# A change to a kernel

A Trainium2 kernel in raw Bass. Each change is traced through the code before it is run; then its result is given, and at the end why.

## The inputs

From the reference program:

~~~python
D_MODEL = 1024
BATCH = 1
SEQ = 1024
DEPTH = 1
DEC_BATCH = 8
DEC_SEQ = 8
PAST_LEN = 8192
PAGE_SIZE = 128
N_META = 16
H_A = 4
DK_A = 128
DV_A = 128
D_QK_A = H_A * DK_A
D_A = H_A * DV_A
D_QKV_A = 2 * D_QK_A + D_A
CONV_A = 4
H_B = 8
P_B = 64
D_B = H_B * P_B
G_B = 2
N_B = 128
D_XBC = D_B + 2 * G_B * N_B
CONV_B = 4
D_C = 512
CONV_C = 3
D_MIX = D_A + D_B + D_C
CHUNK = 64
PROJ_SPLITS = (D_QKV_A, D_A, H_A, H_A, D_XBC, D_B, H_B, D_C, D_C, D_C)
D_PROJ = D_QKV_A + D_A + 2 * H_A + D_XBC + D_B + H_B + 3 * D_C
N_EGROUPS = 4
EXP_PER_GROUP = 4
N_EXPERTS = N_EGROUPS * EXP_PER_GROUP
TOP_K = 2
D_FF_E = 256
EPS = 1e-6
kernel_name = "hymba_gdn_ssd_shortconv_hmoe_step"
~~~

The reference program's inputs, by name, type and shape:

~~~text
x_prompt: float32 [1, 1024, 1024]
x_sample: float32 [8, 8, 1024]
state_gdn: float32 [1, 8, 4, 128, 128]
state_gdn_conv: float32 [1, 8, 3, 1536]
state_ssd: float32 [1, 8, 8, 64, 128]
state_ssd_conv: float32 [1, 8, 3, 1024]
state_sconv: float32 [1, 8, 2, 512]
meta_tokens: float32 [16, 1024]
norm1_w: float32 [1, 1024]
w_in: float32 [1, 1024, 5136]
conv_a_w: float32 [1, 4, 1536]
a_log_a: float32 [1, 4]
dt_bias_a: float32 [1, 4]
onorm_a_w: float32 [1, 128]
conv_b_w: float32 [1, 4, 1024]
conv_b_b: float32 [1, 1024]
a_log_b: float32 [1, 8]
dt_bias_b: float32 [1, 8]
d_skip_b: float32 [1, 8]
onorm_b_w: float32 [1, 512]
conv_c_w: float32 [1, 3, 512]
w_out: float32 [1, 1536, 1024]
norm2_w: float32 [1, 1024]
w_router_g: float32 [1, 1024, 4]
w_router_e: float32 [1, 1024, 16]
w_gate: float32 [1, 16, 1024, 256]
w_up: float32 [1, 16, 1024, 256]
w_down: float32 [1, 16, 256, 1024]
final_norm_w: float32 [1024]
~~~

## The kernel

This version passes the check below. Parts that the changes do not touch are left out, as marked.

~~~python
from contextlib import ExitStack
import numpy as np
import concourse.bass as bass
from concourse import mybir
F32 = mybir.dt.float32
F32R = mybir.dt.float32r
ALU = mybir.AluOpType
ACT = mybir.ActivationFunctionType
AX = mybir.AxisListType
P = 128
D = 1024
KD = D // P
N_META, SEQ = 16, 1024
TP = N_META + SEQ
NSEQ, LSEQ = 8, 8
TS = NSEQ * LSEQ
T = TP + TS
NT, TW = 3, T // 3
HA, DK = 4, 128
HB, PB, GB, NB = 8, 64, 2, 128
CH = 104
# ... lines 22 to 30 left out
NE, NG, EPG, FF, TOPK = 16, 4, 4, 256, 2
NMIX = 12
# ... lines 33 to 35 left out
ROW_G = 32
# ... lines 37 to 46 left out
    def sb(self, name, shape, dt=F32):
        return self.stack.enter_context(self.nc.sbuf_tensor(name, shape, dt))
# ... lines 49 to 64 left out
        self.io, self.hn, self.g_dram = io, hn, g_dram
# ... lines 66 to 94 left out
        gr, rows_a, step = self.gr, self.rows_a, self.act_step
# ... lines 96 to 557 left out
    def __init__(self, m, name, names, before=()):
        self.sem, self.names, self.n, self.before = m.sem(name), names, len(names), list(before)
# ... lines 560 to 564 left out
def bc(col, n):
    return col.unsqueeze(2).to_broadcast([col.shape[0], col.shape[1], n])
R_G, R_SSD, R_Q, R_K, R_B, NROWS = 0, 4, 12, 16, 20, 24
class Columns:
# ... lines 569 to 572 left out
    def of(self, c, n=CH):
        a, b = self.a[0:n, c], self.b[0:n, c]
        return dict(ssd=a[:, 1, HA:NR], sub=a[:, 2, 0:HA], add=a[:, 3, 0:HA], dt=b[:, 1, HA:NR],
                    kd=self.er[0:n, c, 0:HA], xd=self.xd[0:n, c], root=self.root[0:n, c])
# ... lines 577 to 585 left out
def recurrence_phase(nc, io, qkv, x, bcs, rows, columns, ahead, g_dram, masks, xbc_dram):
    L, HP, HPG = CH, HA // 2, HB // GB
    queries, keys, values = qkv
    rows_a, rows_b, rows_c = rows
    with ExitStack() as stack:
# ... lines 591 to 594 left out
        decayed = m.sem("rc_decayed")
# ... lines 596 to 600 left out
        def sb(name, shape):
            return m.sb("rc_" + name, shape)
        heads = [L, HA, L]
        CB = 4
# ... lines 605 to 607 left out
        gb, eb = sb("gb", [L, NROWS - R_SSD, L]), sb("eb", [P, R_B, L])
        dec_t, dec = sb("dect", [L, R_B - R_SSD, L]), sb("dec", [L, 2 * HA, L])
        kd, vb, rhs, drhs = (sb(n, [L, HA, DK]) for n in ("kd", "vb", "rhs", "drhs"))
        M16, mt, lm = sb("m16", heads), sb("mt", heads), sb("lm", heads)
        m2, m2t, m4, m4t, m8 = (sb(n, heads) for n in ("m2", "m2t", "m4", "m4t", "m8"))
        r0, r1, r2, r3 = (sb(n, heads) for n in ("r0", "r1", "r2", "r3"))
        y, yt, y2, y2t, y4 = m2, m2t, m4, m4t, m8
        vv, z1, z2 = r0, r1, r2
        qkt, qg, kg = sb("qkt", heads), sb("qg", [P, HA, L]), sb("kg", [P, HA, L])
        w, S, S1 = sb("w", [L, HA, DK]), sb("s", [P, HA, DK]), sb("s1", [P, HA, DK])
        bt, xdt, xdd = sb("bt", [L, GB, NB]), sb("xdt", [L, HB, PB]), sb("xdd", [L, HB, PB])
        cbt, egs, yst = sb("cbt", [L, HB, L]), sb("egs", [P, 4, L]), sb("yst", [P, 4, L])
        SS, SS1, skip = sb("ss", [P, HB, PB]), sb("ss1", [P, HB, PB]), sb("skip", [P, 4])
        ps = m.ps("rc_ps", [P, 8, 512])
        bank = [ps[:, i, :] for i in range(8)]
        X, Y, Z = (5, 0), (6, 1), (7, 2)
        K, V, KK, QK = bank[1], bank[2], bank[3], bank[4]
        def sq_(b, n=HP):
            return b[0:L, 0:n * L].rearrange("p (h t) -> p h t", h=n)
        def wide(b, n=HP):
            return b[0:L, 0:n * DK].rearrange("p (h t) -> p h t", h=n)
        def tall(b):
            return b[:, 0:HP * L].rearrange("p (h t) -> p h t", h=HP)
        kk_ps = sq_(KK, HA)
        xt_ps = KK[0:L, :].rearrange("p (h t) -> p h t", t=PB)
        cb_ps = QK[0:L, 0:GB * L].rearrange("p (g t) -> p g t", g=GB)
# ... lines 634 to 636 left out
        full, ident, neg_t, neg = masks[:, 0, :], masks[0:L, 0, 0:L], masks[0:L, 1, 0:L], masks[0:L, 2, 0:L]
# ... lines 638 to 647 left out
        def waiter(eng):
            def wait(steps, c, name):
                if c >= 0:
                    eng.wait_ge(steps.sem, steps.at(c, name))
            return wait
        block = stack.enter_context(nc.Block())
        @block.sync
        def _(sp):
# ... lines 656 to 664 left out
            def load_eb(c):
# ... lines 666 to 668 left out
                cut = slice(c * CH, (c + 1) * CH)
# ... lines 670 to 675 left out
            sp.dma_start(skip[:], io["d_skip"]).then_inc(const_loaded, 16)
            load_gs(0)
            sp.wait_ge(rows_done, 5)
            sp.dma_start(g_dram[R_K:R_B], rows_a[96:96 + HA, :]).then_inc(rows_sent, 16)
            sp.dma_start(g_dram[R_B:], rows_a[64:64 + HA, :]).then_inc(rows_sent, 16)
            sp.dma_start(g_dram[R_Q:R_K], rows_b[96:96 + HA, :]).then_inc(rows_sent, 16)
# ... lines 682 to 684 left out
            for c in range(1, NCH):
# ... lines 686 to 688 left out
                if c == 3:
                    sp.dma_start(ahead.gb[:], g_dram[:, TP:T].partition_broadcast(P)).then_inc(ahead.gb_loaded, 16)
            wait(v, NCH - 1, "s1")
            sp.dma_start(io["new_gdn_p"], S[:]).then_inc(moved, 16)
            sp.dma_start(io["new_ssd_p"], SS[:]).then_inc(moved, 16)
            sp.wait_ge(moved, 32)
        @block.gpsimd
        def _(pool):
            wait = waiter(pool)
            def gdn_tables(c):
                col = columns.of(c)
                wait(v, c - 1, "lm")
                wait(v, c - 1, "qkt")
                pool.wait_ge(gg_loaded, 16 * (c + 1))
                pool.tensor_tensor(dec_q, gb_q, bc(col["sub"], L), ALU.subtract).then_inc(q.sem, 1)
                pool.tensor_tensor(dec_k, gb_k, bc(col["sub"], L), ALU.subtract).then_inc(q.sem, 1)
# ... lines 705 to 708 left out
                pool.tensor_tensor(dec_16, bc(col["add"], L), gb_b, ALU.subtract).then_inc(q.sem, 1)
# ... lines 710 to 712 left out
            def ssd_tables(c):
                wait(v, c - 1, "cbt")
                pool.wait_ge(gs_loaded, 16 * (c + 1))
                pool.tensor_tensor(dec_s, gb_s, bc(columns.of(c)["ssd"], L), ALU.subtract).then_inc(q.sem, 1)
                wait(q, c, "s")
                pool.tensor_tensor(dec_s, dec_s, over(neg_t, HB), ALU.add).then_inc(q.sem, 1)
            pool.wait_ge(dve_set, 12)
            pool.wait_ge(cols_done, 1)
            def decay(c):
                wait(a, c, "eb_g")
                wait(v, c - 1, "s1")
                wait(v, c - 1, "ss")
                pool.tensor_tensor(S1[:], S[:], eb[:, R_G:R_SSD, L - 1:L].to_broadcast([P, HA, DK]), ALU.mult
                                   ).then_inc(decayed, 1)
                pool.tensor_tensor(SS1[:], SS[:], eb[:, R_SSD:R_Q, L - 1:L].to_broadcast([P, HB, PB]), ALU.mult
                                   ).then_inc(decayed, 1)
# ... lines 729 to 737 left out
        def _(act):
            wait = waiter(act)
            def copy(dst, src):
                act.copy(dst, src).then_inc(a.sem, 1)
# ... lines 742 to 744 left out
            def exp(dst):
                act.activation(dst, dst, ACT.Exp).then_inc(a.sem, 1)
# ... lines 747 to 759 left out
            def scaled(dst, src, col):
                for h in range(HA):
                    ins = act.activation(dst[:, h, :], src[:, h, :], ACT.Copy, scale=col[:, h:h + 1])
                ins.then_inc(a.sem, 1)
            act.wait_ge(dve_set, 12)
            for c in range(NCH + 1):
                n = CH if c < NCH else TS
                act.wait_ge(turned, c + 1)
                at = bank[c % CB][0:n, :].rearrange("p (r c) -> p r c", c=32)
                act.copy(columns.a[0:n, c], at[:, 0:4, 0:NR])
                act.copy(columns.b[0:n, c], at[:, 5:10:4, 0:NR]).then_inc(cols_done, 1)
# ... lines 771 to 778 left out
            for c in range(NCH):
                col = columns.of(c)
# ... lines 781 to 816 left out
        def _(dve):
            wait = waiter(dve)
            def tt_(dst, x, z, op):
                dve.tensor_tensor(dst, x, z, op).then_inc(v.sem, 1)
# ... lines 821 to 827 left out
            dve.memset(eps[:], DK * EPS).then_inc(dve_set, 1)
            dve.memset(S[:], 0.0).then_inc(dve_set, 1)
            dve.memset(SS[:], 0.0).then_inc(dve_set, 1)
# ... lines 831 to 849 left out
            for c in range(NCH):
                col = columns.of(c)
# ... lines 852 to 854 left out
                def take(name, dst, bank_of, g, view=sq_):
                    wait(p, c, f"{name}{g}")
                    dve.tensor_copy(dst[:, pair(g), :], view(bank[bank_of[g]])).then_inc(v.sem, 1)
# ... lines 858 to 861 left out
                wait(p, c, "kk")
# ... lines 863 to 870 left out
                wait(p, c, "qk")
# ... lines 872 to 877 left out
                wait(p, c, "xt")
# ... lines 879 to 886 left out
                for g in range(GB):
                    hs = slice(g * HPG, (g + 1) * HPG)
                    ins = dve.tensor_tensor(cbt[:, hs, :], cb_ps[:, g:g + 1, :].to_broadcast([L, HPG, L]),
                                            dec_s[:, hs, :], ALU.mult)
                ins.then_inc(v.sem, 1)
                wait(p, c, "ks")
                wait(a, c, "vb")
# ... lines 894 to 898 left out
                wait(p, c, "sy_state")
                wait(a, c, "egs")
                tt_(yst[:], ys_ps, egs[:], ALU.mult)
                wait(p, c, "sy")
                for n in range(4):
                    xn = x[:, n:n + 1, c * CH:(c + 1) * CH]
                    ins = dve.scalar_tensor_tensor(xn, xn, skip[:, n:n + 1], sy_ps[:, n:n + 1, :], ALU.mult, ALU.add)
                ins.then_inc(v.sem, 1)
                wait(v, c, "sy")
# ... lines 908 to 910 left out
                wait(p, c, "sds")
                dve.wait_ge(decayed, 2 * c + 2)
# ... lines 913 to 917 left out
                for g in range(2):
                    wait(p, c, f"ds{g}")
# ... lines 920 to 922 left out
        def _(pe):
            wait = waiter(pe)
# ... lines 925 to 928 left out
            def turn(dst, src, n):
                for h in range(n):
                    mm = pe.transpose(dst[:, h, :], src[:, h, :], full)
                mm.then_inc(p.sem, 1)
            def prod(b, lhs, rhs_, g, view=sq_):
                products(view(bank[b]), lhs, rhs_, range(g * HP, (g + 1) * HP)).then_inc(p.sem, 1)
# ... lines 935 to 947 left out
            for c in range(NCH):
# ... lines 949 to 955 left out
                products(sq_(QK, HA), kc, qc, all_heads).then_inc(p.sem, 1)
                for g, (b, bt_) in enumerate(((Y[0], Z[0]), (X[1], X[0]))):
                    wait(v, c, f"mt{g}")
# ... lines 959 to 973 left out
                wait(v, c, "qkt")
                for g in range(GB):
                    pe.transpose(bt_ps[:, g, :], bcc[:, g, :], full)
                for g in range(GB):
                    mm = pe.matmul(cb_ps[:, g, :], bcc[:, g, :], bcc[:, GB + g, :], start=True, stop=True)
                mm.then_inc(p.sem, 1)
                for g in range(2):
                    wait(a, c, f"m4_{g}")
                    wait(v, c, f"r1_{g}")
                    prod(Y[g], m4t, m4, g)
                    prod(Z[g], m4, r1, g)
                wait(v, c, "kg")
                wait(a, c, "m8_1")
                products(wide(K, HA), kg, S, all_heads).then_inc(p.sem, 1)
                for g in range(2):
                    wait(v, c, f"r2_{g}")
                    prod(X[g], m8, r2, g)
                for g in range(2):
                    wait(v, c, f"r3_{g}")
                    prod(Z[g], r3, lm, g)
                    prod(X[g], lm, r3, g)
                for n in range(4):
                    mm = pe.matmul(ys_ps[:, n, :], SS[:, 2 * n:2 * n + 2, :].rearrange("p h t -> p (h t)"),
                                   bcc[:, GB + n // 2, :], start=True, stop=True)
                mm.then_inc(p.sem, 1)
                wait(v, c, "cbt")
                for h in range(HB):
                    half = slice((h % 2) * PB, (h % 2 + 1) * PB)
                    mm = pe.matmul(sy_ps[half, h // 2, :], xdt[:, h, :], cbt[:, h, :], start=True, stop=True)
                mm.then_inc(p.sem, 1)
                W = HPG * PB
                wait(a, c, "bt")
                for g in range(GB):
                    mm = pe.matmul(QK[:, g * W:(g + 1) * W], bt[:, g, :],
                                   xdd[:, g * HPG:(g + 1) * HPG, :].rearrange("p h t -> p (h t)"), start=True, stop=True)
                mm.then_inc(p.sem, 1)
                for g in range(2):
                    wait(a, c, f"y{g}")
                    wait(v, c, f"yt{g}")
                    wait(v, c, ("sy_state", "rhs")[g])
                    prod(Y[g], yt, y, g)
                    prod(Z[g], y, yt, g)
                wait(v, c, "sy")
                products(wide(KK, HA), r3, rhs, all_heads).then_inc(p.sem, 1)
                for g in range(2):
                    wait(a, c, f"y2t{g}")
                    wait(v, c, f"vv{g}")
                    prod(Y[g], y2t, y2, g)
                    prod(X[g], y2, vv, g)
                for g in range(2):
                    wait(a, c, f"y4_{g}")
                    wait(v, c, f"z1_{g}")
                    prod(Z[g], y4, z1, g)
                o = [tall(bank[X[g]]) for g in range(2)]
                wait(v, c, "qg")
                for h in range(HA):
                    pe.matmul(o[h // HP][:, h % HP, :], S[:, h, :], qg[:, h, :], start=(h % HP == 0), stop=False)
                wait(a, c, "rhs")
                for g in range(2):
                    wait(v, c, f"z2_{g}")
                    prod(Y[g], z2, drhs, g, wide)
                turn(wide(V, HA), tokens(values, min(c + 1, NCH - 1)), HA)
                for g in range(2):
                    wait(v, c, f"w{g}")
                    for h in range(g * HP, (g + 1) * HP):
                        mm = pe.matmul(o[g][:, h % HP, :], w[:, h, :], qkt[:, h, :], start=False, stop=(h % HP == HP - 1))
                    mm.then_inc(p.sem, 1)
                    if g == 0:
# ... lines 1042 to 1060 stand in the diff
        m = Memory(nc, stack)
        p, v, a = Steps(m, "ds_pe", SAM_PE), Steps(m, "ds_dve", SAM_DVE), Steps(m, "ds_act", SAM_ACT)
        q = Steps(m, "ds_pool", SAM_POOL)
        gb, gb_loaded = ahead.gb, ahead.gb_loaded
        state_moved, sstate_moved = m.sem("ds_state"), m.sem("ds_sstate")
        skip_loaded, neg_set = m.sem("ds_skipl"), m.sem("ds_neg")
# ... lines 1067 to 1086 stand in the diff
            return bank[i][0:L, 0:HA * L].rearrange("p (h t) -> p h t", h=HA)
        def wide(i):
            return bank[i][0:L, :].rearrange("p (h t) -> p h t", h=HA)
        def tall(i):
# ... lines 1091 to 1103 stand in the diff
        @block.sync
        def _(sp):
# ... lines 1106 to 1127 stand in the diff
            def copy(dst, src):
                act.copy(dst, src).then_inc(a.sem, 1)
            def exp(dst, src):
                act.activation(dst, src, ACT.Exp).then_inc(a.sem, 1)
            wait(v, "neg_b")
            exp(dec[:], dec[:])
            act.wait_ge(gb_loaded, 16)
# ... lines 1135 to 1162 stand in the diff
            tt_(dec[:], dec[:], over(neg, HA), ALU.add)
            tt_(dec_k, gb[0:L, R_K:R_B], bc(col["sub"], L), ALU.subtract)
# ... lines 1165 to 1177 stand in the diff
            wait(a, "dec_t")
            dve.scalar_tensor_tensor(mt[:], sq_(3), -1.0, dec_k, ALU.mult, ALU.mult).then_inc(v.sem, 1)
            wait(v, "mt")
            tt_(r0[:], mt[:], over(ident, HA), ALU.add)
            wait(p, "v")
# ... lines 1183 to 1192 stand in the diff
            wait(p, "cb")
            for g in range(GB):
                hs = slice(g * HPG, (g + 1) * HPG)
# ... lines 1196 to 1263 stand in the diff
            def each(dst, lhs, rhs_):
                for h in range(HA):
                    mm = pe.matmul(dst[:, h, :], lhs(h), rhs_(h), start=True, stop=True)
                mm.then_inc(p.sem, 1)
            def prod(dst, lhs, rhs_):
# ... lines 1269 to 1353 stand in the diff
SPARES = 4
NTILE = -(-T // P)
NL = NG + NE
MIX_ORDER = ((0, 0), (1, 0), (0, 1))
U32, I32 = mybir.dt.uint32, mybir.dt.int32
def in_turn(i):
    return (i % NG) * EPG + i // NG
def tile_rows(t):
    return min(P, T - t * P)
def mix_phase(nc, io, q, x, z_dram, yc_dram, masks, ones, lg, h2_dram, x2_dram):
    LAND = 3
    with ExitStack() as stack:
        m = Memory(nc, stack)
        w_r = [m.sb(f"o_w{i}", [P, KD, NMIX, P], F32R) for i in ("hi", "lo")]
        mixed = [m.sb(f"o_mix{i}", [P, 2, NMIX, P], F32R) for i in ("hi", "lo")]
        land = m.sb("o_land", [P, LAND, NMIX * P])
        mix, z, xt = m.sb("o_mix", [P, NMIX, P]), m.sb("o_z", [P, 8, P]), m.sb("o_xt", [P, KD, P])
        sq, h2t, w2r = m.sb("o_sq", [P, 8, P]), m.sb("o_h2t", [P, KD, P]), m.sb("o_w2r", [P, D])
        wr, ow, yw = m.sb("o_wr", [P, KD, NL]), m.sb("o_ow", [P, 1]), m.sb("o_yw", [P, 4])
        eps, rs = m.sb("o_eps", [P, 1]), m.sb("o_rs", [P, NTILE, 1])
        rows_of = land[:].rearrange("p a c -> p (a c)")
        x2, h2 = rows_of[:, 0:D], [rows_of[:, (1 + b) * D:(2 + b) * D] for b in range(2)]
        ps_x = m.ps("o_psx", [P, 2, 2, 512])
        ps_a, ps_b, ps_h = m.ps("o_psa", [P, 512]), m.ps("o_psb", [P, 512]), m.ps("o_psh", [P, 2, 512])
        w_loaded = [m.sem(f"o_w{b}") for b in range(LAND)]
        z_loaded, yc_loaded, xt_loaded, consts = m.sem("o_zl"), m.sem("o_ycl"), m.sem("o_xtl"), m.sem("o_consts")
# ... lines 1380 to 1388 left out
        def cols(t):
            return slice(t * P, t * P + tile_rows(t))
        @block.sync
        def _(sp):
# ... lines 1393 to 1403 left out
            def load_xt(t):
                sp.dma_start(xt[:, :, 0:tile_rows(t)], io["xT"][:, :, cols(t)]).then_inc(xt_loaded, 16)
# ... lines 1406 to 1425 left out
        def _(pool):
            for t in range(NTILE):
# ... lines 1428 to 1430 left out
                if t == 0:
                    for i in range(SPARES):
                        pool.dma_start(x2_dram[T + i * P:T + (i + 1) * P, :], x2).then_inc(x2_sent, 16)
# ... lines 1434 to 1439 left out
        def _(act):
# ... lines 1441 to 1450 left out
            def roots(t):
# ... lines 1452 to 1454 left out
                act.activation(sq[:, 0:4, 0:n], ps_a[:, 0:4 * n].rearrange("p (h t) -> p h t", h=4), ACT.Sqrt,
                               scale=1.0 / DK, bias=eps[:]).then_inc(rooted, 1)
                act.wait_ge(summed, 2 * t + 2)
                act.activation(sq[:, 4:6, 0:n], ps_b[:, 0:2 * n].rearrange("p (h t) -> p h t", h=2), ACT.Sqrt,
                               scale=0.5 / DK, bias=eps[:]).then_inc(rooted, 1)
# ... lines 1460 to 1466 left out
            def norm(t):
# ... lines 1468 to 1471 left out
                act.copy(x2[0:n].rearrange("p (h c) -> p h c", h=2), ps_x[0:n, t % 2]).then_inc(x2_taken, 1)
# ... lines 1473 to 1478 left out
            def turn(t):
                n = tile_rows(t)
                act.wait_ge(turned, 2 * t + 1)
                act.copy(h2t[:, :, 0:n], ps_h[:, :, 0:4 * n].rearrange("p h (k c) -> p h k c", k=4)
                         if n == P else ps_h[:, :, :].rearrange("p h (k c) -> p h k c", k=4)[:, :, :, 0:n]
                         ).then_inc(h2t_done, 1)
# ... lines 1485 to 1504 left out
        def _(dve):
# ... lines 1506 to 1518 left out
            def scale(t):
# ... lines 1520 to 1531 left out
                for j in range(4):
                    ins = dve.scalar_tensor_tensor(mix[:, 4 + j, 0:n], mix[:, 4 + j, 0:n], yw[:, j:j + 1],
                                                   sq[:, 4 + j // 2, 0:n], ALU.mult, ALU.mult)
                ins.then_inc(scaled, 1)
# ... lines 1536 to 1578 left out
        def _(pe):
# ... lines 1580 to 1611 left out
            def turn(t):
                n = tile_rows(t)
                pe.wait_ge(h2_done, t + 1)
                if t:
                    pe.wait_ge(h2t_done, t)
                for k in range(KD):
                    mm = pe.transpose(ps_h[:, k // 4, (k % 4) * P:(k % 4) * P + n], h2[t % 2][0:n, k * P:(k + 1) * P],
                                      masks[0:n, 0, 0:n])
                mm.then_inc(turned, 1)
# ... lines 1621 to 1653 left out
def expert_phase(nc, io, ex, lg, idx_in, idx_out, slot_w, tab, masks, ones, h2_dram, x2_dram):
    R, YB, IN_FLIGHT = NBLK, 3, 3
    NT9, NK = NTILE, TOPK * NTILE
    with ExitStack() as stack:
# ... lines 1658 to 1662 left out
        at = [m.sb(f"e_at{i}", [P, 2, 2, P], F32R) for i in ("hi", "lo")]
# ... lines 1664 to 1672 left out
        flat = win[:].rearrange("p a k f -> p (a k f)")
# ... lines 1674 to 1677 left out
        def sb(name, *shape, dt=F32):
            return m.sb("r_" + name, [P, *shape], dt)
        mx, e, s, pt, eq, hot = (sb("mx", NT9, 1), sb("e", NT9, NG), sb("s", NT9, 1), sb("pt", NT9, 1),
                                 sb("eq", NT9, NG), sb("hot", NT9, NG))
        prod, ls = sb("prod", NT9, NG, EPG), sb("ls", NT9, EPG)
        hots, vals = [sb(f"hot{k}", NT9, EPG) for k in range(2)], [sb(f"v{k}", NT9, 1) for k in range(2)]
        both, sel = sb("both", TOPK, NT9, NE), sb("sel", NT9, NE)
        tok_i, tok, valid = sb("toki", NT9, dt=I32), sb("tok", NT9), sb("valid", NT9, 1)
        lane_i, lane, step_i, step = sb("lanei", P, dt=I32), sb("lane", P), sb("stepi", NBLK + 1, dt=I32), sb("step", NBLK + 1)
        upto, restart, counts = sb("upto", P), sb("restart", NE, NT9), sb("counts", NE, NT9)
        incl, gt, n_blocks, ended, base = (sb("incl", NE, NT9), sb("gt", NE, NT9), sb("nblk", NE), sb("ended", NE),
                                           sb("base", NE))
# ... lines 1690 to 1712 left out
        def _(sp):
# ... lines 1714 to 1750 left out
        def _(pool):
# ... lines 1752 to 1765 left out
            for i in range(1, NE - 1, 2):
                ins = pool.memset(alt[:, i:i + 1], -1.0)
# ... lines 1768 to 1784 left out
        def _(pe):
# ... lines 1786 to 1940 left out
            def wide(ap, n):
                return ap.to_broadcast([P, NT9, n])
# ... lines 1943 to 2104 left out
        masks = m.sb("masks", [P, 7, P])
# ... lines 2106 to 2117 left out
                bcs = mi.sb("bcs", [P, 4, T])
# ... lines 2119 to 2143 left out
        np.eye(P, dtype=np.float32),
# ... lines 2145 to 2159 left out
    at = {}
# ... lines 2161 to 2163 left out
        at[name] = w[:, start:start + n]
# ... lines 2165 to 2180 left out
    io = {
        "xT": tokens.T.reshape(KD, P, T).transpose(1, 0, 2),
        "masks": mask_constants(),
        "norm1_w": columns(f("norm1_w")[0]), "norm2_w": columns(f("norm2_w")[0]),
        "w_gates": gates.reshape(KD, P, P).transpose(1, 0, 2), "gate_bias": bias, "gate_alog": alog,
        "w_in": stationary(blocks, NCONV + NZ + 3 * NC),
# ... lines 2187 to 2209 left out
    io = {n: nc.dram_tensor("in_" + n, a.shape, F32, kind="ExternalInput").ap() for n, a in arrays.items()}
# ... lines 2211 to 2226 left out
~~~

## The check

Each version is built for the chip and then run in the instruction-level simulator with its race detector on. The run must end, and the outputs must be finite and agree with the reference within bounds. A version can fail by a data race, a semaphore race, a deadlock, NaN or inf, wrong values, a read of memory that it has not written, or a refusal by the build. The simulator fills memory that was never written with NaN and refuses most reads of bytes that still belong to an earlier tile.

## Change 1, to the kernel above

~~~diff
--- before.py
+++ after.py
@@ -1042,19 +1042,18 @@
                         wait(v, c, "ss")
                     products((KK, QK)[g][:, 0:HP * DK].rearrange("p (h t) -> p h t", h=HP), kd, w,
                              range(g * HP, (g + 1) * HP)).then_inc(p.sem, 1)
-SAM_PE = ["kk", "k", "v", "qk", "m2", "m2t", "bt", "xt", "cb", "ks_state", "m4", "r1", "ks", "o_state", "r2",
-          "w", "sy_state", "sy", "o"] + [f"ds{h}" for h in range(HA)] + ["sds0_0", "sds0_1", "sds1_0", "sds1_1"]
-SAM_DVE = ["sub_b", "neg_b", "sub_k", "sub_q", "sub_s", "neg_k", "neg_qs", "kg", "qg", "m", "mt", "r0", "vb", "qkt",
-           "kd", "m2t", "xdt", "xdd", "cbt", "cs", "r1", "rhs", "r2"] + [f"decayed{h}" for h in range(HA)] + ["w"] + [
-           f"spread{h}" for h in range(HA)] + ["sspread0", "ss_decayed", "o", "sy_skip", "sy"] + [
-           f"s{h}" for h in range(HA)] + ["sspread1_0", "sspread1_1", "ss0_0", "ss0_1", "ss1_0", "ss1_1"]
-SAM_ACT = ["dec", "eb", "dec_t", "m2", "bt", "ks_state", "m4", "o_state", "sy_state"]
-SAM_POOL = ["k_st", "v_st", "b_st", "x_st"]
+SAM_PE = ["kk", "k", "v", "qk", "m2", "m2t", "xt", "bt", "cb", "m4", "r1", "states", "r2", "sy", "sy_state", "w", "o",
+          "y", "sds0_0", "sds1_0", "sds0_1", "sds1_1"] + [f"ds{h}" for h in range(HA)]
+SAM_DVE = ["sub_b", "neg_b", "sub_k", "sub_q", "sub_s", "neg_k", "neg_qs"] + [f"fan{h}" for h in range(HA)] + [
+           "m", "mt", "r0", "vb", "qkt", "c_fan", "m2t", "kd", "xdt", "xdd", "cbt", "r1", "sspread", "rhs", "r2", "yst", "w"] + [
+           f"spread{h}" for h in range(HA)] + ["ss0_0", "ss1_0", "ss0_1", "ss1_1", "o", "sy"] + [f"s{h}" for h in range(HA)]
+SAM_ACT = ["dec", "eb", "dec_t", "egt0", "egt1", "m2", "bt", "m4", "o_state"]
+SAM_POOL = ["clear", "clear_c"] + [f"decayed{h}" for h in range(HA)] + ["ss_decayed0", "ss_decayed1"]
 class Ahead:
     def __init__(self, m):
         self.gb, self.gb_loaded = m.sb("ds_gb", [P, NROWS, TS]), m.sem("ds_gb")
 def sampled_phase(nc, io, qkv, x, bcs, columns, ahead, masks):
-    L, HPG = TS, HB // GB
+    L, HPG, HALF = TS, HB // GB, NSEQ // 2
     queries, keys, values = qkv
     W = HPG * PB
     with ExitStack() as stack:
@@ -1067,20 +1066,20 @@
         def sb(name, shape):
             return m.sb("ds_" + name, shape)
         heads = [L, HA, L]
-        kst, vst, bst, xst = sb("kst", [P, HA, L]), sb("vst", [P, HA, L]), sb("bst", [P, GB, L]), sb("xst", [P, 4, L])
         eb = sb("eb", [P, R_B, L])
         dec_t, dec, neg_k = sb("dect", [L, R_B - R_SSD, L]), sb("dec", heads), sb("negk", [L, L])
-        kg, kd, vb = sb("kg", [P, HA, L]), sb("kd", [L, HA, DK]), sb("vb", [L, HA, DK])
-        qkt, qg = sb("qkt", heads), sb("qg", [P, HA, L])
+        kd, vb = sb("kd", [L, HA, DK]), sb("vb", [L, HA, DK])
+        qkt = sb("qkt", heads)
         M, mt, r0, r1 = (sb(x, heads) for x in ("m", "mt", "r0", "r1"))
         m2, m2t = sb("m2", heads), sb("m2t", heads)
         m4, r2, rhs, w = M, m2t, vb, vb
-        S, spread = sb("s", [P, NSEQ, HA, DK]), sb("spread", [L, HA, NSEQ, DK])
-        kst2, yst = sb("kst2", [P, HA, L]), sb("yst", [P, HA, L])
-        ost = kst2
+        S, SS = sb("s", [P, NSEQ, HA, DK]), sb("ss", [P, NSEQ, HB, PB])
+        fan, c_fan = sb("fan", [P, HA * NSEQ * P + 2 * L]), sb("cfan", [P, GB * NSEQ * L + L])
+        spread = fan[0:L, 0:HA * HALF * DK].rearrange("p (h b t) -> p h b t", h=HA, b=HALF)
+        sspread, seq_in_half = sb("sspread", [L, GB, HALF, W]), sb("seqin", [L, HALF])
+        ost, yst, egt = sb("ost", [P, HA, DK]), sb("yst", [P, HPG, PB]), sb("egt", [P, HPG])
         bt, xdt, xdd = sb("bt", [L, GB, NB]), sb("xdt", [L, HB, PB]), sb("xdd", [L, HB, PB])
-        cbt, cs, skip = sb("cbt", [L, HB, L]), sb("cs", [P, HB, L]), sb("skip", [P, 4])
-        SS, sspread = sb("ss", [P, NSEQ, HB, PB]), sb("sspread", [L, NSEQ, W])
+        cbt, skip = sb("cbt", [L, HB, L]), sb("skip", [P, 4])
         bank = [m.ps(f"ds_ps{i}", [P, 512]) for i in range(8)]
         col = columns.of(NCH, TS)
         def sq_(i):
@@ -1091,13 +1090,21 @@
             return bank[i][:, 0:HA * L].rearrange("p (h t) -> p h t", h=HA)
         xt_ps = bank[2][0:L, :].rearrange("p (h t) -> p h t", t=PB)
         cb_ps = bank[3][0:L, 0:GB * L].rearrange("p (g t) -> p g t", g=GB)
+        states_ps = bank[0][:].rearrange("p (h t) -> p h t", h=HA)
+        sy_state_ps = bank[1][:, 0:W].rearrange("p (h t) -> p h t", h=HPG)
         full, ident, neg_t, neg = masks[:, 0, :], masks[0:L, 0, 0:L], masks[0:L, 4, 0:L], masks[0:L, 5, 0:L]
-        seq_of = masks[0:TS, 6, 0:NSEQ].unsqueeze(2)
         dec_s, dec_q, dec_k = dec_t[:, 0:HB], dec_t[:, HB:HB + HA], dec_t[:, HB + HA:]
+        SDS, DS = (((4, 6), (0, 5)), ((1, 7), (4, 6))), ((0, 5), (1, 7), (2, 3), (4, 6))
+        halves = [slice(i * HALF * LSEQ, (i + 1) * HALF * LSEQ) for i in range(2)]
         def over(mask, n):
             return mask.unsqueeze(1).to_broadcast([L, n, L])
         def sampled(ap):
             return ap[..., TP:T]
+        def by_seq(ap):
+            return ap.rearrange("p (b t) -> p b t", t=LSEQ)
+        def fanned(ap, base, window):
+            step = window + LSEQ
+            return ap[:, base:base + NSEQ * step].rearrange("p (b s) -> p b s", s=step)[:, :, 0:LSEQ]
         def waiter(eng):
             return lambda steps, name: eng.wait_ge(steps.sem, steps.at(0, name))
         block = stack.enter_context(nc.Block())
@@ -1106,22 +1113,38 @@
             wait = waiter(sp)
             sp.dma_start(S[:], io["state_gdn"]).then_inc(state_moved, 16)
             sp.dma_start(skip[:], io["d_skip"]).then_inc(skip_loaded, 16)
+            sp.dma_start(SS[:], io["state_ssd"]).then_inc(sstate_moved, 16)
+            sp.wait_ge(sstate_moved, 16)
+            def of_pass(ap, i):
+                return ap.rearrange("p (s b) h t -> p s b (h t)", s=2)[:, :, 2 * i:2 * i + 2]
+            for i in range(2):
+                wait(v, f"ss1_{i}")
+                sp.dma_start(of_pass(io["new_ssd_s"], i), of_pass(SS[:], i)).then_inc(sstate_moved, 16)
             sp.wait_ge(state_moved, 16)
-            sp.dma_start(SS[:], io["state_ssd"]).then_inc(sstate_moved, 16)
-            wait(v, f"s{HA - 1}")
-            sp.dma_start(io["new_gdn_s"], S[:]).then_inc(state_moved, 16)
-            for half in range(2):
-                seqs = slice(4 * half, 4 * half + 4)
-                wait(v, f"ss1_{half}")
-                sp.dma_start(io["new_ssd_s"][:, seqs], SS[:, seqs]).then_inc(sstate_moved, 16)
-            sp.wait_ge(state_moved, 32)
+            for h in range(HA):
+                wait(v, f"s{h}")
+                sp.dma_start(io["new_gdn_s"][:, :, h], S[:, :, h]).then_inc(state_moved, 16)
             sp.wait_ge(sstate_moved, 48)
+            sp.wait_ge(state_moved, 16 * (HA + 1))
         @block.gpsimd
         def _(pool):
-            pool.tensor_copy(kst[:], sampled(keys)).then_inc(q.sem, 1)
-            pool.tensor_copy(vst[:], sampled(values)).then_inc(q.sem, 1)
-            pool.tensor_copy(bst[:], sampled(bcs[:, 0:GB])).then_inc(q.sem, 1)
-            pool.tensor_copy(xst[:], sampled(x)).then_inc(q.sem, 1)
+            wait = waiter(pool)
+            pool.memset(fan[:], 0.0).then_inc(q.sem, 1)
+            pool.memset(c_fan[:], 0.0).then_inc(q.sem, 1)
+            last = eb[:, R_G:R_Q, :].rearrange("p h (b t) -> p h b t", t=LSEQ)[:, :, :, LSEQ - 1:LSEQ]
+            wait(a, "eb")
+            pool.wait_ge(state_moved, 16)
+            wait(p, "states")
+            for h in range(HA):
+                pool.tensor_tensor(S[:, :, h, :], S[:, :, h, :], last[:, R_G + h].to_broadcast([P, NSEQ, DK]), ALU.mult
+                                   ).then_inc(q.sem, 1)
+            pool.wait_ge(sstate_moved, 16)
+            wait(p, "sy_state")
+            for g in range(GB):
+                hs = slice(g * HPG, (g + 1) * HPG)
+                pool.tensor_tensor(SS[:, :, hs, :], SS[:, :, hs, :],
+                                   last[:, R_SSD + g * HPG:R_SSD + (g + 1) * HPG].rearrange("p h b t -> p b h t").to_broadcast(
+                                       [P, NSEQ, HPG, PB]), ALU.mult).then_inc(q.sem, 1)
         @block.scalar
         def _(act):
             wait = waiter(act)
@@ -1135,28 +1158,23 @@
             exp(eb[:, 0:R_B], gb[:, 0:R_B])
             wait(v, "neg_qs")
             exp(dec_t[:], dec_t[:])
+            for g in range(GB):
+                exp(egt[g * L:(g + 1) * L, :], col["ssd"][:, g * HPG:(g + 1) * HPG])
             wait(p, "m2")
             copy(m2[:], sq_(6))
             wait(p, "bt")
             copy(bt[:], bank[6][0:L, 0:GB * NB].rearrange("p (g s) -> p g s", g=GB))
-            wait(p, "ks_state")
-            copy(kst2[:], tall(0))
             wait(p, "m4")
             copy(m4[:], sq_(7))
-            wait(p, "o_state")
-            copy(ost[:], tall(4))
-            wait(p, "sy_state")
-            copy(yst[:], tall(1))
+            wait(p, "states")
+            copy(ost[:], states_ps)
         @block.vector
         def _(dve):
             wait = waiter(dve)
             def tt_(dst, x, z, op):
                 dve.tensor_tensor(dst, x, z, op).then_inc(v.sem, 1)
-            def spread_xdd(g, b0, n):
-                flat = xdd[:, g * HPG:(g + 1) * HPG, :].rearrange("p h t -> p (h t)").unsqueeze(1)
-                tt_(sspread[:, b0:b0 + n], flat.to_broadcast([TS, n, W]),
-                    seq_of[:, b0:b0 + n].to_broadcast([TS, n, W]), ALU.mult)
             dve.scalar_tensor_tensor(neg_k[:], ident, NEG, neg_t, ALU.mult, ALU.add).then_inc(neg_set, 1)
+            dve.tensor_tensor(seq_in_half[:], masks[0:L, 6, 0:HALF], masks[0:L, 6, HALF:NSEQ], ALU.add).then_inc(neg_set, 1)
             dve.wait_ge(gb_loaded, 16)
             tt_(dec[:], bc(col["add"], L), gb[0:L, R_B:], ALU.subtract)
             wait(v, "sub_b")
@@ -1165,13 +1183,17 @@
             tt_(dec_q, gb[0:L, R_Q:R_K], bc(col["sub"], L), ALU.subtract)
             tt_(dec_s, gb[0:L, R_SSD:R_Q], bc(col["ssd"], L), ALU.subtract)
             wait(v, "sub_k")
-            dve.wait_ge(neg_set, 1)
+            dve.wait_ge(neg_set, 2)
             tt_(dec_k, dec_k, over(neg_k[:], HA), ALU.add)
             wait(v, "sub_s")
             tt_(dec_t[:, 0:NR], dec_t[:, 0:NR], over(neg_t, NR), ALU.add)
             wait(a, "eb")
-            tt_(kg[:], sampled(keys), eb[:, R_K:R_B], ALU.mult)
-            tt_(qg[:], sampled(queries), eb[:, R_Q:R_K], ALU.mult)
+            wait(q, "clear")
+            for h in range(HA):
+                for i, (src, row) in enumerate(((keys, R_K), (queries, R_Q))):
+                    ins = dve.tensor_tensor(fanned(fan, h * NSEQ * P + i * L, P), by_seq(src[:, h, TP:T]),
+                                            by_seq(eb[:, row + h, :]), ALU.mult)
+                ins.then_inc(v.sem, 1)
             wait(a, "dec")
             wait(p, "kk")
             dve.scalar_tensor_tensor(M[:], sq_(3), -1.0, dec[:], ALU.mult, ALU.mult).then_inc(v.sem, 1)
@@ -1183,10 +1205,14 @@
             tt_(vb[:], wide(2), bc(col["root"], DK), ALU.mult)
             wait(p, "qk")
             tt_(qkt[:], sq_(4), dec_q, ALU.mult)
+            wait(q, "clear_c")
+            for g in range(GB):
+                ins = dve.tensor_copy(fanned(c_fan, g * NSEQ * L, L), by_seq(bcs[:, GB + g, TP:T]))
+            ins.then_inc(v.sem, 1)
+            wait(p, "m2t")
+            dve.tensor_copy(m2t[:], sq_(5)).then_inc(v.sem, 1)
             wait(p, "k")
             tt_(kd[:], wide(1), bc(col["kd"], DK), ALU.mult)
-            wait(p, "m2t")
-            dve.tensor_copy(m2t[:], sq_(5)).then_inc(v.sem, 1)
             wait(p, "xt")
             tt_(xdt[:], xt_ps, bc(col["dt"], PB), ALU.mult)
             tt_(xdd[:], xt_ps, bc(col["xd"], PB), ALU.mult)
@@ -1196,68 +1222,54 @@
                 ins = dve.tensor_tensor(cbt[:, hs, :], cb_ps[:, g:g + 1, :].to_broadcast([L, HPG, L]),
                                         dec_s[:, hs, :], ALU.mult)
             ins.then_inc(v.sem, 1)
-            for g in range(GB):
-                hs = slice(g * HPG, (g + 1) * HPG)
-                ins = dve.tensor_tensor(cs[:, hs, :], sampled(bcs[:, GB + g:GB + g + 1]).to_broadcast([P, HPG, L]),
-                                        eb[:, R_SSD + g * HPG:R_SSD + (g + 1) * HPG, :], ALU.mult)
-            ins.then_inc(v.sem, 1)
             wait(p, "r1")
             tt_(r1[:], sq_(5), r0[:], ALU.add)
+            wait(v, "xdd")
+            for g in range(GB):
+                flat = xdd[:, g * HPG:(g + 1) * HPG, :].rearrange("p h t -> p (h t)").unsqueeze(1)
+                ins = dve.tensor_tensor(sspread[:, g], flat.to_broadcast([L, HALF, W]),
+                                        seq_in_half[:].unsqueeze(2).to_broadcast([L, HALF, W]), ALU.mult)
+            ins.then_inc(v.sem, 1)
             wait(v, "vb")
-            wait(p, "ks")
-            tt_(rhs[:], vb[:], wide(7), ALU.subtract)
+            wait(p, "states")
+            tt_(rhs[:], vb[:], states_ps[0:L], ALU.subtract)
             wait(v, "r1")
             wait(p, "r2")
             tt_(r2[:], sq_(5), r1[:], ALU.add)
-            def last_of(h):
-                return eb[:, R_G + h, :].rearrange("p (b t) -> p b t", t=LSEQ)[:, :, LSEQ - 1:LSEQ]
-            dve.wait_ge(state_moved, 16)
-            wait(p, "o_state")
-            for h in range(HA):
-                tt_(S[:, :, h, :], S[:, :, h, :], last_of(h).to_broadcast([P, NSEQ, DK]), ALU.mult)
+            wait(a, "egt1")
+            wait(p, "sy_state")
+            tt_(yst[:], sy_state_ps, bc(egt[:], PB), ALU.mult)
             wait(p, "w")
             dve.tensor_copy(w[:], wide(7)).then_inc(v.sem, 1)
             wait(v, "w")
             for h in range(HA):
-                tt_(spread[:, h], w[:, h, :].unsqueeze(1).to_broadcast([TS, NSEQ, DK]),
-                    seq_of.to_broadcast([TS, NSEQ, DK]), ALU.mult)
-            spread_xdd(0, 0, NSEQ)
-            dve.wait_ge(sstate_moved, 16)
-            wait(p, "sy_state")
-            last = eb[:, R_SSD:R_Q, :].rearrange("p h (b t) -> p b h t", t=LSEQ)[:, :, :, LSEQ - 1:LSEQ]
-            tt_(SS[:], SS[:], last.to_broadcast([P, NSEQ, HB, PB]), ALU.mult)
-            wait(a, "o_state")
+                tt_(spread[:, h], w[:, h, :].unsqueeze(1).to_broadcast([L, HALF, DK]),
+                    seq_in_half[:].unsqueeze(2).to_broadcast([L, HALF, DK]), ALU.mult)
+            for i in range(2):
+                for g in range(GB):
+                    wait(q, f"ss_decayed{g}")
+                    wait(p, f"sds{g}_{i}")
+                    for half in range(2):
+                        b = HALF * half + 2 * i
+                        new = SS[:, b:b + 2, g * HPG:(g + 1) * HPG, :]
+                        ins = dve.tensor_tensor(new, bank[SDS[i][g][half]][:].rearrange("p (b h t) -> p b h t", b=2, t=PB),
+                                                new, ALU.add)
+                    ins.then_inc(v.sem, 1)
             wait(p, "o")
-            tt_(sampled(queries), tall(2), ost[:], ALU.add)
-            wait(p, "sy")
+            dve.tensor_copy(sampled(queries), tall(2)).then_inc(v.sem, 1)
+            wait(p, "y")
             dve.wait_ge(skip_loaded, 16)
             for n in range(4):
                 xn = sampled(x[:, n:n + 1])
-                ins = dve.scalar_tensor_tensor(xn, xn, skip[:, n:n + 1], tall(0)[:, n:n + 1, :], ALU.mult, ALU.add)
+                ins = dve.scalar_tensor_tensor(xn, xn, skip[:, n:n + 1], tall(3)[:, n:n + 1, :], ALU.mult, ALU.add)
             ins.then_inc(v.sem, 1)
-            wait(a, "sy_state")
-            wait(v, "sy_skip")
-            tt_(sampled(x), sampled(x), yst[:], ALU.add)
             for h in range(HA):
-                wait(v, f"decayed{h}")
+                wait(q, f"decayed{h}")
                 wait(p, f"ds{h}")
                 for half in range(2):
-                    old = S[:, 4 * half:4 * half + 4, h, :]
-                    ins = dve.tensor_tensor(old, bank[(h % 2) * 2 + 4 + half][:].rearrange("p (b t) -> p b t", t=DK), old,
-                                            ALU.add)
+                    old = S[:, HALF * half:HALF * half + HALF, h, :]
+                    ins = dve.tensor_tensor(old, bank[DS[h][half]][:].rearrange("p (b t) -> p b t", t=DK), old, ALU.add)
                 ins.then_inc(v.sem, 1)
-            for half in range(2):
-                wait(p, f"sds0_{half}")
-                spread_xdd(1, 4 * half, 4)
-            wait(v, "ss_decayed")
-            for g in range(GB):
-                for half in range(2):
-                    wait(p, f"sds{g}_{half}")
-                    for j in range(2 * half, 2 * half + 2):
-                        new = SS[:, 2 * j:2 * j + 2, g * HPG:(g + 1) * HPG, :]
-                        ins = dve.tensor_tensor(new, bank[4 * g + j][:].rearrange("p (b h t) -> p b h t", b=2, t=PB), new,
-                                                ALU.add)
-                    ins.then_inc(v.sem, 1)
         @block.tensor
         def _(pe):
             wait = waiter(pe)
@@ -1269,85 +1281,89 @@
                 each(dst, lambda h: lhs[:, h, :], lambda h: rhs_[:, h, :])
             def turn(dst, src, ident_):
                 for h in range(HA):
-                    mm = pe.transpose(dst[:, h, :], src[:, h, :], ident_)
+                    mm = pe.transpose(dst[:, h, :], src[:, h, TP:T], ident_)
                 mm.then_inc(p.sem, 1)
-            def with_states(dst, src):
-                for h in range(HA):
-                    for b in range(NSEQ):
-                        cut = slice(b * LSEQ, (b + 1) * LSEQ)
-                        mm = pe.matmul(dst[:, h, cut], S[:, b, h, :], src[:, h, cut], start=True, stop=True)
-                mm.then_inc(p.sem, 1)
-            wait(q, "k_st")
-            prod(sq_(3), kst, kst)
-            turn(wide(1), kst, full)
-            wait(q, "v_st")
-            turn(wide(2), vst, full)
-            each(sq_(4), lambda h: kst[:, h, :], lambda h: queries[:, h, TP:T])
+            each(sq_(3), lambda h: keys[:, h, TP:T], lambda h: keys[:, h, TP:T])
+            turn(wide(1), keys, full)
+            turn(wide(2), values, full)
+            each(sq_(4), lambda h: keys[:, h, TP:T], lambda h: queries[:, h, TP:T])
             wait(v, "mt")
             prod(sq_(6), mt, M)
             prod(sq_(5), M, mt)
-            wait(q, "x_st")
+            wait(v, "vb")
+            for n in range(4):
+                mm = pe.transpose(bank[2][0:L, n * P:(n + 1) * P], x[:, n, TP:T], full)
+            mm.then_inc(p.sem, 1)
             wait(a, "m2")
             for g in range(GB):
-                mm = pe.transpose(bank[6][0:L, g * NB:(g + 1) * NB], bst[:, g, :], full)
-            mm.then_inc(p.sem, 1)
-            wait(v, "vb")
-            for n in range(4):
-                mm = pe.transpose(bank[2][0:L, n * P:(n + 1) * P], xst[:, n, :], full)
+                mm = pe.transpose(bank[6][0:L, g * NB:(g + 1) * NB], bcs[:, g, TP:T], full)
             mm.then_inc(p.sem, 1)
             for g in range(GB):
-                mm = pe.matmul(cb_ps[:, g, :], bst[:, g, :], bcs[:, GB + g, TP:T], start=True, stop=True)
+                mm = pe.matmul(cb_ps[:, g, :], bcs[:, g, TP:T], bcs[:, GB + g, TP:T], start=True, stop=True)
             mm.then_inc(p.sem, 1)
-            pe.wait_ge(state_moved, 16)
-            wait(v, "kg")
-            with_states(tall(0), kg)
             wait(v, "m2t")
             prod(sq_(7), m2t, m2)
             prod(sq_(5), m2, r0)
-            wait(a, "ks_state")
+            pe.wait_ge(state_moved, 16)
+            for h in range(HA):
+                wait(v, f"fan{h}")
+                for b in range(NSEQ):
+                    at = (h * NSEQ + b) * P
+                    mm = pe.matmul(states_ps[:, h, :], fan[:, at:at + P], S[:, b, h, :], start=(h == 0 and b == 0),
+                                   stop=(b == NSEQ - 1), skip_group_check=True)
+            mm.then_inc(p.sem, 1)
             wait(a, "m4")
-            turn(wide(7), kst2, full)
-            wait(v, "qkt")
-            with_states(tall(4), qg)
             wait(v, "r1")
             prod(sq_(5), m4, r1)
+            wait(v, "cbt")
+            for h in range(HB):
+                half = slice((h % 2) * PB, (h % 2 + 1) * PB)
+                mm = pe.matmul(tall(3)[half, h // 2, :], xdt[:, h, :], cbt[:, h, :], start=(h < 2), stop=False,
+                               skip_group_check=True)
+            mm.then_inc(p.sem, 1)
+            pe.wait_ge(sstate_moved, 16)
+            wait(v, "kd")
+            for b in range(NSEQ):
+                for g in range(GB):
+                    at = (g * NSEQ + b) * L
+                    mm = pe.matmul(sy_state_ps[g * L:(g + 1) * L], c_fan[:, at:at + L], SS[:, b, g * HPG:(g + 1) * HPG, :],
+                                   start=(b == 0), stop=(b == NSEQ - 1))
+            mm.then_inc(p.sem, 1)
+            wait(v, "rhs")
             wait(v, "r2")
             prod(wide(7), r2, rhs)
-            pe.wait_ge(sstate_moved, 16)
-            wait(v, "cs")
-            for h in range(HB):
-                half = slice((h % 2) * PB, (h % 2 + 1) * PB)
-                for b in range(NSEQ):
-                    cut = slice(b * LSEQ, (b + 1) * LSEQ)
-                    mm = pe.matmul(tall(1)[half, h // 2, cut], SS[:, b, h, :], cs[:, h, cut], start=True, stop=True)
-            mm.then_inc(p.sem, 1)
-            for h in range(HB):
-                half = slice((h % 2) * PB, (h % 2 + 1) * PB)
-                mm = pe.matmul(tall(0)[half, h // 2, :], xdt[:, h, :], cbt[:, h, :], start=True, stop=True)
-            mm.then_inc(p.sem, 1)
             wait(v, "w")
-            prod(tall(2), w, qkt)
+            for h in range(HA):
+                pe.matmul(tall(2)[:, h, :], w[:, h, :], qkt[:, h, :], start=(h == 0), stop=False, skip_group_check=True)
             wait(a, "o_state")
             for h in range(HA):
+                mm = pe.matmul(tall(2)[:, h, :], ost[:, h, :], masks[:, 0, L:2 * L], start=False, stop=True,
+                               skip_group_check=True)
+            mm.then_inc(p.sem, 1)
+            wait(v, "yst")
+            for n in range(4):
+                rows = slice(n // 2 * L, (n // 2 + 1) * L)
+                mm = pe.matmul(tall(3)[:, n, :], yst[:, n % 2 * 2:n % 2 * 2 + 2, :].rearrange("p h t -> p (h t)"),
+                               masks[:, 0, rows], start=False, stop=True, skip_group_check=True)
+            mm.then_inc(p.sem, 1)
+            wait(v, "sspread")
+            wait(a, "bt")
+            for i in range(2):
+                for g in range(GB):
+                    if (i, g) == (1, 1):
+                        wait(v, "ss0_0")
+                    for half in range(2):
+                        mm = pe.matmul(bank[SDS[i][g][half]][:], bt[halves[half], g, :],
+                                       sspread[halves[half], g, 2 * i:2 * i + 2].rearrange("p b t -> p (b t)"),
+                                       start=True, stop=True)
+                    mm.then_inc(p.sem, 1)
+            for h in range(HA):
                 wait(v, f"spread{h}")
-                if h >= 2:
-                    wait(v, f"s{h - 2}")
+                wait(v, ("ss1_0", "ss0_1", "sy", "ss1_1")[h])
                 for half in range(2):
-                    mm = pe.matmul(bank[(h % 2) * 2 + 4 + half][:], kd[:, h, :],
-                                   spread[:, h, 4 * half:4 * half + 4, :].rearrange("p b t -> p (b t)"),
-                                   start=True, stop=True)
+                    mm = pe.matmul(bank[DS[h][half]][:], kd[halves[half], h, :],
+                                   spread[halves[half], h].rearrange("p b t -> p (b t)"), start=True, stop=True)
                 mm.then_inc(p.sem, 1)
-            wait(v, "sy")
-            wait(v, "sspread0")
-            for g in range(GB):
-                for half in range(2):
-                    if g:
-                        wait(v, f"s{HA - 1}")
-                        wait(v, f"sspread1_{half}")
-                    for j in range(2 * half, 2 * half + 2):
-                        mm = pe.matmul(bank[4 * g + j][:], bt[:, g, :],
-                                       sspread[:, 2 * j:2 * j + 2, :], start=True, stop=True)
-                    mm.then_inc(p.sem, 1)
 BLK = 128
 NBLK = (TOPK * T - 2) // BLK + NE
 SLOTS = NBLK * BLK
~~~

### Trace

1. Hunks in order.
   - The step lists are renamed and reordered.
   - `kst`..`xst`, `kg`, `qg`, `cs` and `kst2` go. `fan` [128,4224], `c_fan` [128,1088], `seq_in_half`, `ost` and `egt` come, `yst` is reshaped, and `spread` aliases `fan`.
   - PSUM views `states_ps` (bank 0) and `sy_state_ps` (bank 1) are added, with bank tables `SDS` and `DS`.
   - SP reorders the state DMAs.
   - Pool clears the fans and decays S and SS.
   - ACT adds `egt` and copies `states_ps`.
   - DVE fills the fans, builds half spreads and updates SS before S.
   - PE reads keys, values, x and bcs directly, accumulates state products through the fans, and uses 32-row contractions.

2. Do the names match the increments?
   - PE emits kk, k, v, qk, m2, m2t, xt, bt, cb, m4, r1, states, r2, sy, sy_state, w, o, y, then sds0_0, sds1_0, sds0_1, sds1_1 (i outer, g inner), then ds0..3.
   - DVE emits seven table steps, fan0..3, m, mt, r0, vb, qkt, c_fan, m2t, kd, xdt, xdd, cbt, r1, sspread, rhs, r2, yst, w, spread0..3, the four ss steps, o, sy, s0..3.
   - ACT has nine steps and Pool eight.
   - All four agree with the lists.

3. Bounds. `fanned(fan, h*1024 + i*64, 128)` has step 136 and ends at base+1088. For h=3, i=1 that is 3136+1088 = 4224, the exact width. Sequence b lands at h*1024+b*128+i*64+8b, which is window b, column i*64+8b. `c_fan` ends at 512+576 = 1088, exact. Each PE window therefore holds one sequence's tokens and zeros elsewhere.

4. Who writes those zeros? `pool.memset(fan[:], 0.0)` gives "clear", and DVE does `wait(q, "clear")` before fan0. PE waits `fan{h}`, so the memset reaches it through DVE. "clear_c" precedes c_fan, and PE's `wait(v, "kd")` lies after c_fan in DVE's order. The reads are initialised.

5. Is `spread` written while PE still reads `fan`? The region is partitions 0–63, columns 0–2047. DVE passed `wait(p, "states")` before rhs, well before spread0, so the last fan read is over.

6. Accumulation bits. In states, only h=0,b=0 has start, and it covers 128 partitions of bank 0. The Trainium skill on PSUM says such a matmul clears the bits of the whole bank over the quadrants it writes, so h=1,b=0 overwrites and b=1..7 add. For sy, `start=(h < 2)` clears quadrants 0–1 at h=0 and 2–3 at h=1; h=2..7 then overwrite fresh columns, and y adds to set bits. For o, h=0 clears bank 2, the rest overwrite, and the `ost` products add. In sy_state, g=0 uses partitions 0–63 and g=1 uses 64–127, separate quadrants, each with its own start. No partial sum is lost.

7. Values.
   - `masks[:, 0, L:2*L]` picks rows 64–127 of `ost`, the query half.
   - For y, n=3 takes heads 2–3 of group 1 with identity columns 64–127, which are heads 6 and 7.
   - `egt` rows g*64+t hold exp of `col["ssd"]`, the column counterpart of the rows in `gb_s`; both are used in `dec_s` as one sum.
   - `seq_in_half[t,j]` is 1 when t's sequence mod 4 is j. Tokens 32–63 give sequences 4–7, and the DVE target `b = HALF*half + 2*i` agrees.
   - lhsT and rhs of those products both start at 0 or at 32.

8. PSUM reuse by PE, bank by bank.
   - Bank 0: rhs and o_state are waited before sds1_0.
   - Bank 1: kd before sy_state, yst before sds0_1.
   - Bank 2: vb before xt, w (after xdd) before o, "sy" (after o) before ds2.
   - Bank 3: mt (earlier than vb) before cb, cbt before sy, "sy" before ds2.
   - Bank 4: qkt precedes sspread; ss0_0 precedes sds1_1; ss1_1 precedes ds3.
   - Bank 5: m2t, r1, r2, then ss1_0 before ds0.
   - Bank 6: m2 and bt.
   - Bank 7: m4, w, then ss0_1 before ds1.
   - The two row tiles always target different banks.

9. Do two reading engines share a bank? After "states", ACT runs `copy(ost[:], states_ps)` and DVE runs `tt_(rhs[:], vb[:], states_ps[0:L], ALU.subtract)`. Both read bank 0, quadrants 0–1, and no wait orders one against the other. The Trainium skill states that on silicon even ScalarE-read with VectorE-read raises a collision. As memory accesses they are two reads of settled data, and neither result depends on order unless the detector models this read pairing. In the printed recurrence one increment covers both the `bt_ps` transposes and `cb_ps`, but the bank of `bt_ps` is left out and settles nothing. This stays open as the main exposure.

10. S and SS. Pool waits "states" before scaling S and "sy_state" before SS, so PE has finished reading. DVE waits `decayed{h}` and `ss_decayed{g}` before adding. SP waits ss1_i, then s{h}, before the stores. `of_pass(…, i)` takes sequences 2i, 2i+1 of each half, exactly those finished by ss1_i. Final totals are 16+32 = 48 and 16+64 = 80. The waits for 16 on PE and Pool happen causally before any store is issued, so no later increment can satisfy them early.

11. Deadlock? DVE's yst needs PE sy_state, whose own waits are for kd and the load; the DVE steps that PE waits for ahead of it, r1 and cbt among them, also come before yst. PE's w product needs rhs and r2, both before yst. PE's second wait, "w", comes after its product. sds1_1 needs ss0_0, which needs sds0_0 and Pool's ss_decayed0, released by sy_state. ds2 needs "sy", which needs o and y, both already issued. There is no cycle.

12. In-place aliases. `m4 = M` is written after p "m4", later than both M products. `r2 = m2t` is written after p "r2", later than the m4 product. `w = vb` is written after p "w". The queries and x tails are overwritten after o and y, when PE has finished with them.

13. Operands. Pool touches only SBUF. DVE inputs start at partition 0. ACT writes `egt[64:128]` from input partitions 0–63; the Trainium skill does not say this is disallowed. In SBUF about 8576 floats per partition go and 8136 come, so space shrinks.

14. Weighing. Ordering, values, counts and bounds close on printed lines. The riskiest new access is the pair of reads of bank 0. Against PE the closing lines are `wait(v, "rhs")` and `wait(a, "o_state")`; between the two readers no line closes it. Two reads change no data, so a clean run is the likelier forecast, with a bank-conflict report as the main alternative.

Verdict before the run: it passes the check (chance of passing: 63 in 100).

### Result

The version failed with a data race.

~~~text
PsumBankConflict: PSUM bank conflict (core 0): Activation READ(ds_ps0) and the earlier DVE READ(ds_ps0) both use PSUM bank 0, partitions 0-31, and nothing orders them: the earlier instruction is DVE instruction #798 and engine Activation is only synchronized with DVE instructions through #789.
Prior Instruction I-5312 : DVE TensorTensor wait:S[ds_pe]>=12 out=[dt.float32@ds_vb_set:[[512, 64], [1, 512]]] in=[dt.float32@ds_vb_set:[[512, 64], [1, 512]], dt.float32@ds_ps0_set:[[512, 64], [1, 512]]] op=AluOpType.subtract  update:S[ds_dve]++1
Current Instruction I-5254 : ACT TensorCopy wait:S[ds_pe]>=12 out=[dt.float32@ds_ost_set:[[512, 128], [1, 512]]] in=[dt.float32@ds_ps0_set:[[512, 128], [1, 512]]]  update:S[ds_act]++1
~~~

## Trying a fix

Step 9 found this: Activation I-5254, the `ost` copy, and DVE I-5312, the `rhs` subtract, both wait only for ds_pe >= 12 ("states") and read ds_ps0. A repair can order them; making ACT's last step wait for `rhs` delays no earlier ACT step.

~~~diff
--- before.py
+++ after.py
@@ -1168,4 +1168,5 @@
             copy(m4[:], sq_(7))
             wait(p, "states")
+            wait(v, "rhs")
             copy(ost[:], states_ps)
         @block.vector
~~~

The copy now starts after the subtract has completed, so the two reads of bank 0 are ordered. `rhs` needs no `o_state`, and the copy is ACT's last step, so no cycle forms. Counts and space are unchanged. The other banks that ACT and DVE both read, 6 and 7, are ordered through PE waits. What remains is a fault that the early stop hid, in values or in group handling. Chance of passing: 83 in 100.

The patched version passed the check.

The run confirms that the added `wait(v, "rhs")` orders the two reads of bank 0 and that no second fault shows in the simulator; the patched version was not run on a chip. The patch cures the fault and leaves the change whole. It gives up the overlap of the `ost` copy with the subtract. A DVE wait on "o_state" before the subtract would be another place to mend.

## Why change 1 failed

The deciding rule is on the Trainium skill's PSUM page: two engines on one bank and 32-partition quadrant at once conflict even when both only read. Before the change ACT copied bank 0 into `kst2`, PE transposed that into bank 7, and DVE took `rhs` from `wide(7)`, so the two readers used different banks.

A chip is exposed too: the page measured ScalarE-read with VectorE-read raising `PSUM_COLLISION`, with mostly wrong data, when the accesses overlap.

The trace in hindsight. Step 9 found the exact pair and the exact rule, then left it open: "neither result depends on order unless the detector models this read pairing". Step 14 turned that into a likely clean run. The assumption was that a race needs a write. The PSUM page says that colliding readers mostly get wrong data, so "Two reads change no data" misses the hazard. With both readers released by the same printed wait and no wait between them, the finding was complete.

Step 8 holds within its stated scope: for bank 0 it checks PE's reuse after both readers, which says nothing about the readers against each other. Step 13's float counts recount correctly: 8576 removed and 8136 added per partition.

To carry over. When a change lets ScalarE and VectorE both read one PSUM bank in a shared 32-partition quadrant, look for what orders the two reads, either a wait of one on the other or a chain of waits through another engine; a read against a read is a conflict by the PSUM skill page.
